# A change to a kernel

A Trainium2 kernel in raw Bass. Each change is traced through the code before it is run; then its result is given, and at the end why.

## The inputs

From the reference program:

~~~python
D_MODEL = 1024
BATCH = 1
SEQ = 256
DEPTH = 2
N_A = DEPTH // 2
N_B = DEPTH - N_A
M_HEADS = 4
M_DQK = 128
M_DV = D_MODEL // M_HEADS
M_CHUNK = 64
M_SPLITS = [M_HEADS * M_DQK, 2 * M_HEADS * M_DQK, 2 * M_HEADS * M_DQK + M_HEADS * M_DV,
            2 * M_HEADS * M_DQK + 2 * M_HEADS * M_DV, 2 * M_HEADS * M_DQK + 2 * M_HEADS * M_DV + M_HEADS]
M_IN = 2 * M_HEADS * M_DQK + 2 * M_HEADS * M_DV + 2 * M_HEADS
A_HEADS = 8
A_DH = D_MODEL // A_HEADS
ROT_DIM = A_DH // 4
ROPE_THETA = 500000.0
MOBA_BLOCK = 256
MOBA_TOPK = 3
Q_BLOCK = 128
D_FF = 2816
CONV_W = 3
EPS = 1e-6
D_CONV = 512
CONV_WIDTH = 31
N_HEADS = 8
D_HEAD_OUT = 64
D_ATTN = N_HEADS * D_HEAD_OUT
D_MIX = D_CONV + D_ATTN
Q_LORA = 256
KV_LORA = 128
N_IDX_HEADS = 8
D_IDX = 64
TOPK_MAX = 256
N_BUCKETS = 32
MAX_DISTANCE = 128
SPLIT_SIZES = (D_CONV, D_CONV, D_CONV, Q_LORA, KV_LORA, D_IDX, N_IDX_HEADS, D_ATTN)
D_IN_PROJ = sum(SPLIT_SIZES)
_drawn_inputs = setup_inputs
def setup_inputs(seed=0):
    out = dict(first_inputs(seed))
    for name, value in second_inputs(seed + 1).items():
        if name != "x":
            out[name + "_2"] = value
    return out
def setup_inputs(seed=0):
    import zlib
    import numpy as np
    out = dict(_drawn_inputs(seed))
    spreads = {}
    factors = {'kv_norm': 3.752,
     'k_norm': 4.663,
     'b_norm': 5.331,
     'b_q_norm': 4.8,
     'f_conv_b': 2.697,
     'conv_b_2': 3.037,
     'conv_ln_b_2': 4.277,
     'conv_ln_g_2': 2.87,
     'q_norm_g_2': 3.891,
     'kv_norm_g_2': 4.371,
     'g_post_2': 2.717}
    for name, (base, spread) in spreads.items():
        noise = np.random.default_rng([zlib.crc32(name.encode()), seed]).standard_normal(out[name].shape)
        drawn = base * np.exp(spread * noise) if base else spread * noise
        out[name] = __import__('jax').numpy.asarray(drawn.astype(out[name].dtype))
    for name, factor in factors.items():
        out[name] = (out[name] * factor).astype(out[name].dtype)
    return out
~~~

## The kernel

This version passes the check below. Parts that the changes do not touch are left out, as marked.

~~~python
from contextlib import ExitStack
import numpy as np
import concourse.bass as bass
from concourse import mybir
F32 = mybir.dt.float32
ALU = mybir.AluOpType
ACT = mybir.ActivationFunctionType
AX = mybir.AxisListType
P = 128
T = 256
TB = T // P
D = 1024
DC = D // P
# ... lines 14 to 18 left out
D_FF = 2816
FF_STEPS = D_FF // 256
DEPTH = 2
D_CONV, TAPS = 512, 31
CC = D_CONV // P
# ... lines 24 to 92 left out
def model(nc, I, out):
    with ExitStack() as ctx:
# ... lines 95 to 97 left out
        def S(name):
            if name not in sems:
                sems[name] = ctx.enter_context(nc.semaphore(name))
            return sems[name]
        ring = sb("ring", [P, RING, 2048])
        fring = sb("fring", [P, 2, 3, 2048])
        work = sb("work", [P, 6 * 2048])
        hT = sb("hT", [P, DC, T])
        xg = sb("xg", [P, DC, T])
# ... lines 107 to 114 left out
        rcol = sb("rcol", [P, TB])
# ... lines 116 to 118 left out
        pb = [ctx.enter_context(nc.psum_tensor(f"bank{i}", [P, 512], F32)) for i in range(8)]
        def W(a, b):
            return work[:, a:b]
        def pc(name, w, at=0):
# ... lines 123 to 126 left out
        def three(ap, n):
            return ap.rearrange("p (a b) -> p a b", a=n)
        ident = pc("ident", P)
        rbc = rstd[:, 0:T]
        rbc2 = rbc.unsqueeze(1).broadcast_to([P, 2, T])
        m_q, m_k = three(W(0, 1024), 4), three(W(1024, 2048), 4)
        m_v = three(W(2048, 4096), TB)
        m_o = three(W(4096, 6144), DC)
        m_num = three(W(6144, 8192), DC)
        m_oc = [W(4096 + 1024 * i, 5120 + 1024 * i).rearrange("p (j c t) -> p j c t", j=2, c=2) for i in range(2)]
        m_gw = W(8192, 8704).rearrange("p (k n) -> p k n", k=DC)
# ... lines 138 to 143 stand in the diff
        SCORE_BANK = (3, 1)
        O_HALF_BANK = ((0, 1), (7, 4))
        NUM_BANK = (4, 5, 2, 3)
        SPREAD_BANK = (4, 5)
        F_BANK = (5, 2)
        K_RAW, V_RAW, O_RAW = (6144, 7168), 6144, (8192, 9216)
        fr1 = fring[:, 1, :, :].rearrange("p a b -> p (a b)")
# ... lines 151 to 153 left out
        m_t = [fring[:, 0, 2, 512 * i:512 * i + 512].rearrange("p (k n) -> p k n", k=4) for i in range(4)]
# ... lines 155 to 162 left out
        a_xq = three(W(0, 2048), DC)
        a_qT = three(W(0, 2048), 8)
        a_kt, a_qt = three(W(2048, 4096), TB), three(W(4096, 6144), TB)
# ... lines 166 to 245 left out
        def slot8(n):
            return slot(n).rearrange("p (k n) -> p k n", k=8)
# ... lines 248 to 273 left out
        ring_count, before = [], []
# ... lines 275 to 279 left out
        def arrived(eng, n):
            eng.wait_ge(S(f"ring{place(n)}"), ring_count[n])
        def product(eng, n):
            eng.wait_ge(S("product"), n + 1)
        OUT_PARTS = (((0, 512), (512, 1024)), ((0, 512), (512, 768), (768, 1024)))
        OUT_BY_ACT = 3
# ... lines 286 to 304 left out
        def _(sp):
# ... lines 306 to 323 left out
            def load_ada(l, k):
                src = I["w_ada_2"][l].rearrange("(k p) n -> p k n", p=P)
                for half in range(2):
                    sp.wait_ge(S("ada_free"), 2 * (8 * l + k) + half + 1)
# ... lines 328 to 330 left out
            def ffn_loads(f):
                sp.wait_ge(S("up_done"), FF_STEPS * f + 1)
# ... lines 333 to 339 left out
            sp.dma_start(ident, I["consts"][:, 0:P]).then_inc(S("ident_in"), 16)
            for n, sems in enumerate((("first_w", "x_in1", "x_in2", "ring0"), ("second_w", "ring1"))):
                w, wide = cut(I["a_w_in"][0], 256 * n), DC // len(sems)
                for m, sem in enumerate(sems):
                    sp.dma_start(slot8(n)[:, wide * m:wide * (m + 1), :], w[:, wide * m:wide * (m + 1), :])                        .then_inc(S(sem), 16)
            for n in (2, 3):
                load(n)
            sp.wait_ge(S("preset"), 3)
            w = I["a_w_in"][0].rearrange("(k p) n -> p k n", p=P)
            sp.dma_start(m_gw[:, :, 0:4], w[:, :, 3072:3076]).then_inc(S("gw_in"), 16)
            sp.dma_start(m_gw[:, :, 32:36], w[:, :, 3076:3080]).then_inc(S("gw_in"), 16)
            sp.dma_start(sml[0:4, 160:161], I["a_b_gates"][0, 0, :].unsqueeze(1)).then_inc(S("gw_in"), 16)
            sp.dma_start(sml[32:36, 160:161], I["a_b_gates"][0, 1, :].unsqueeze(1)).then_inc(S("gw_in"), 16)
# ... lines 353 to 356 left out
            for name, first, r, m in PIECES:
                src = I[name] if name in I else flat[name]
                if name in ("kv_norm", "k_norm"):
                    src = src.rearrange("(c p) -> c p", p=P)
                elif name == "conv_w_2":
                    src = src.rearrange("l j (c p) -> (l j c) p", p=P)
                elif name in I:
                    src = src.rearrange("l (c p) -> (l c) p", p=P)
                elif "conv_w" in name:
                    src = src.rearrange("j c p -> (j c) p")
# ... lines 367 to 373 left out
            product(sp, 11)
# ... lines 375 to 378 left out
                load(n)
            sp.wait_ge(S("rows_out"), 16)
            row = 3 * P + 1
            sp.dma_start(bass.AP(skewed, 0, [[row, P], [P * row, 8], [1, 3 * P]]),
# ... lines 383 to 394 stand in the diff
            for n in range(36, 40):
                load(n)
            sp.wait_ge(S("bias_skewed"), 16)
            for dst, at, wide in ((biasT[:, :, 0:P], 2 * P - 1, P), (biasT[:, :, P:DIAG], P - 1, T)):
                sp.dma_start(dst, bass.AP(skewed, at, [[3 * P, P], [P * row, 8], [1, wide]])).then_inc(S("bias_in"), 16)
            sp.wait_ge(S("down_done"), 2 * FF_STEPS)
            for l in range(DEPTH):
                if l > 0:
                    sp.wait_ge(S("vals_done"), 2 * l)
                sp.dma_start(w_qidx, I["w_qidx_2"][l].rearrange("(k p) n -> p k n", p=P))\
                    .then_inc(S("small_in"), 16)
                sp.dma_start(w_uv, I["w_uv_2"][l].rearrange("h p n -> p h n")).then_inc(S("small_in"), 16)
                for n in (range(40, 48) if l == 0 else range(48, 64)):
                    load(n)
            sp.wait_ge(S("gains_set"), 2)
# ... lines 410 to 412 left out
            sp.wait_ge(S("gain_row_out"), 16)
            sp.dma_start(gain_all, bass.AP(gain_row, 0, [[0, P], [1, D]])).then_inc(S("gain_in"), 16)
            for n, (b, lo, hi) in enumerate((b, lo, hi) for b in range(TB) for lo, hi in OUT_PARTS[b]):
                if n != OUT_BY_ACT:
                    sp.wait_ge(S("out_ready"), n + 1)
                    sp.dma_start(out[0, P * b:P * (b + 1), lo:hi], h_tok[:, b, lo:hi]).then_inc(S("stored"), 16)
            sp.wait_ge(S("stored"), 80)
# ... lines 420 to 426 left out
        def _(act):
            done = [0]
            def link(ins):
                done[0] = done[0] + 1
                ins.then_inc(S("act_step"), 1)
                return done[0]
            def after(n):
                act.wait_ge(S("act_step"), n)
# ... lines 435 to 437 left out
            def guess(nn, tmp, dst):
                if nn >= 1:
                    act.wait_ge(S("rstd_done"), nn)
                nc.scalar.activation(dst, tmp, ACT.Exp, scale=-0.5).then_inc(S("guess_done"), 1)
# ... lines 442 to 479 left out
            def first_out(u, dst, bank):
                act.wait_ge(S("three_done"), u + 1)
                nc.scalar.activation(dst, bank, ACT.Copy).then_inc(S("p1_out"), 1)
# ... lines 483 to 494 left out
            act.dma_start(scratch.ap(), work[0:8, 11904:12288]).then_inc(S("rows_out"), 16)
            def v_first_out(p):
                if p == 1:
                    act.wait_ge(S("m_raw"), 3)
                first_out(2 + p, W(V_RAW + 1536, V_RAW + 1792), pb[V_BANK[p][0]][:, T * p:T * (p + 1)])
            def v_scaled(p):
                act.wait_ge(S("m_raw"), 3 + p)
                act.wait_ge(S("rcol_done"), 1)
                raw = W(V_RAW, V_RAW + 1024).rearrange("p (j b n) -> p j b n", j=2, b=TB)
                for b in range(TB):
                    nc.scalar.activation(three(m_v[:, b, 512 * p:512 * p + 512], 2), raw[:, :, b, :],
                                         ACT.Copy, scale=rcol[:, b:b + 1]).then_inc(S("m_v_out"), 1)
# ... lines 507 to 523 left out
            def numer(h):
                act.wait_ge(S("m_num_done"), h + 1)
                bank = three(pb[NUM_BANK[h]][:, :], 2)
                nc.scalar.activation(m_num[:, 2 * h:2 * h + 2, :], bank, ACT.Copy).then_inc(S("m_num_out"), 1)
# ... lines 528 to 551 left out
            o_sigmoid(2)
            o_first_out(3)
            o_sigmoid(3)
            def ffn(f):
# ... lines 556 to 562 stand in the diff
                    for v in range(2):
                        for c in range(2):
                            n = 22 * v + 2 * i + c
                            nc.scalar.activation(f_t[v][:, c, :], f_u[:, v, c, 0:T], ACT.Identity,
                                                 bias=col(f"f_conv_b{f}", n),
                                                 scale=col(f"f_conv_w{f}", n)).then_inc(S("tap0_done"), 1)
# ... lines 569 to 571 left out
                g0 = FF_STEPS * f
# ... lines 573 to 578 left out
                step(g0 + FF_STEPS - 1, FF_STEPS - 1, (g0 + FF_STEPS - 1) % 2)
            squares(1)
            root(2, 2, 2, pb[0][:, 0:T], D)
            tables(SILU)
            nc.scalar.activation(cact[:, :], cols[:, COLS["c_2"][0]:COLS["c_2"][0] + 8], ACT.Silu)\
                .then_inc(S("cact_done"), 1)
# ... lines 585 to 591 stand in the diff
                for b in range(TB):
                    c = 256 * (s % 4)
                    nc.scalar.activation(dst[:, b, c:c + 256], pb[banks[s]][:, 256 * b:256 * b + 256],
                                         ACT.Copy, scale=rcol[:, b:b + 1]).then_inc(S("tok_out"), 1)
            def head_squares(i):
                act.wait_ge(S("tok_out"), 8 * (i + 1))
                if i == 0:
                    act.wait_ge(S("rows_out"), 16)
                if i == 1:
                    act.wait_ge(S("rot_done"), 1)
                src = (a_kt, a_qt)[i]
# ... lines 603 to 614 stand in the diff
            for i, dst in ((0, a_kT), (1, a_qT)):
# ... lines 616 to 622 stand in the diff
                    if gate is not None:
                        gate(n)
                    if n < 8:
                        h = 8 * a + n
                        act.wait_ge(S("max_done"), h + 1)
                        for b, (x, y) in enumerate(((0, P), (P, DIAG))):
                            at = 136 + 2 * (n % 2) + b
                            nc.scalar.activation(p_sb[n % 2][:, x:y], sc_sb[n % 2][:, x:y], ACT.Exp,
                                                 scale=-1.0, bias=sml[:, at:at + 1],
                                                 accum_out=sml[:, at + 4:at + 5])\
                                .then_inc(S("exp_done"), 1)
                    if 1 <= n < 9:
                        h = 8 * a + n - 1
                        act.wait_ge(S("p_turned"), h + 1)
                        nc.scalar.activation(pt_sb[(n - 1) % 2], pb[2 + (n - 1) % 2][:, 0:DIAG], ACT.Copy)\
# ... lines 638 to 651 left out
            def attend(l):
                tables(LN_EXP)
                for n in range(9):
                    if n >= 1:
                        act.wait_ge(S("recip_done"), 8 * l + n)
                        for b, (x, y) in enumerate(((0, P), (P, DIAG))):
                            at = 144 + 2 * ((n - 1) % 2) + b
                            ins = nc.scalar.activation(p_sb[(n - 1) % 2][:, x:y], p_sb[(n - 1) % 2][:, x:y], ACT.Copy,
                                                       scale=sml[:, at:at + 1])
                        ins.then_inc(S("p_ready"), 1)
                    if n < 8:
                        h = 8 * (1 + l) + n
                        act.wait_ge(S("max_done"), h + 1)
                        for b, (x, y) in enumerate(((0, P), (P, DIAG))):
                            at = 136 + 2 * (n % 2) + b
                            nc.scalar.activation(p_sb[n % 2][:, x:y], sc_sb[n % 2][:, x:y], ACT.Exp,
                                                 scale=-1.0, bias=sml[:, at:at + 1],
# ... lines 669 to 680 left out
            def layer(l):
                tables(LN_EXP)
                for m in range(4):
                    act.wait_ge(S("h_ready"), 4 * (4 + l) + m + 1)
                    nc.scalar.activation(xr[:, 2 * m + 1, 0:T], hT[:, 2 * m + 1, :], ACT.Copy,
                                         scale=gains[l][0][:, 2 * m + 1:2 * m + 2]).then_inc(S("xr_odd"), 1)
# ... lines 687 to 693 left out
                def tap0(c):
# ... lines 695 to 697 left out
                    nc.scalar.activation(b_y[:, c, :], b_a[:, c, 0:T], ACT.Identity,
                                         bias=col("conv_b_2", 4 * l + c),
                                         scale=col("conv_w_2", 124 * l + c)).then_inc(S("conv0_done"), 1)
# ... lines 701 to 778 left out
                for b in range(TB):
                    for j in range(2):
                        if l == b == j == 1:
# ... lines 782 to 789 left out
                            after(link(nc.scalar.activation(sml[:, 7:8], sml[:, 16:17], ACT.Ln,
                                                            scale=1.0 / D, bias=sml[:, 17:18])))
# ... lines 792 to 801 left out
                        if j == 1:
# ... lines 803 to 806 left out
                            after(link(nc.scalar.activation(sml[:, 6 + b:7 + b], sml[:, 2 + b:3 + b], ACT.Ln,
                                                            scale=1.0 / D, bias=sml[:, 4 + b:5 + b])))
# ... lines 809 to 815 left out
            lo, hi = OUT_PARTS[1][OUT_BY_ACT - 2]
            act.dma_start(out[0, P:T, lo:hi], h_tok[:, 1, lo:hi]).then_inc(S("stored"), 16)
        @block.tensor
        def _(pe):
# ... lines 820 to 830 left out
            def token(n, bank, x, x_ready=None):
                arrived(pe, n)
                for b in range(TB):
                    for k in range(DC):
                        if b == 0 and x_ready is not None:
                            x_ready(k)
                        last = mm(bank[:, T * b:T * (b + 1)], x[:, k, P * b:P * (b + 1)], slot8(n)[:, k, :],
                                  start=(k == 0), stop=(k == DC - 1))
                last.then_inc(S("product"), 1)
# ... lines 840 to 846 left out
            def xg_ready(base):
# ... lines 848 to 886 left out
            x11, x12, x21, x22 = xg[:, 0:4, 0:P], xg[:, 0:4, P:T], xg[:, 4:8, 0:P], xg[:, 4:8, P:T]
            def factors(p, i):
                val, gate = [slot8(n) for n in M_PAIRS[p]]
                return ((val[:, 0:4], x11), (val[:, 4:8], x21), (m_s2[p % 2], m_t[1]), (m_s1[p % 2], m_t[0]),
                        (gate[:, 0:4], m_t[2]), (m_sl[p % 2], x22), (gate[:, 4:8], m_t[3]))[i]
            def by_features(p, c, banks, which):
                for i in which:
                    w, x = factors(p, i)
                    dst = pb[banks[0]][:, P * i:P * i + P] if i < 3 else pb[banks[1]][:, P * (i - 3):P * (i - 2)]
# ... lines 896 to 939 left out
            first, second, third, fourth = [pb[i] for i in V_BANK[0]]
# ... lines 941 to 972 left out
            first, second, third, fourth = [pb[i] for i in V_BANK[1]]
# ... lines 974 to 1018 left out
            def gate_half(u):
# ... lines 1020 to 1022 left out
                if u >= 2:
                    pe.wait_ge(S("m_raw"), 3 + u)
# ... lines 1025 to 1028 left out
                by_features(p, c, O_HALF_BANK[c], (2,)).then_inc(S("three_done"), 1)
# ... lines 1030 to 1035 left out
                else:
                    last.then_inc(S("product"), 2)
# ... lines 1038 to 1046 left out
            pe.wait_ge(S("m_raw"), 7)
# ... lines 1048 to 1053 left out
            last.then_inc(S("product"), 1)
# ... lines 1055 to 1063 left out
            def ffn(f, nth):
                g0 = FF_STEPS * f
                def up_plain(g, par, turn, x_ready, between):
                    pe.wait_ge(S(f"f_up{par}"), 32 * turn)
                    for j in range(2):
                        w = fring[:, par, j, :].rearrange("p (k n) -> p k n", k=8)
                        for c in range(2):
                            for k in range(DC):
                                if j == 0 and c == 0:
                                    x_ready(k)
                                if j == 0 and c == 1 and k == 4:
                                    between()
                                last = mm(pb[6 + j][:, T * c:T * (c + 1)], w[:, k, P * c:P * (c + 1)],
# ... lines 1077 to 1083 stand in the diff
                            pe.wait_ge(S("u_ready"), g)
                        if first and c == 0:
                            pe.wait_ge(S("x_s_ready"), f + 1)
                        one, two = pb[4 + 2 * c], pb[5 + 2 * c]
                        for bank, at, w, x in ((one, 0, val[:, 0:4], x_s[:, 0:4, 0:P]),
                                               (one, 1, val[:, 4:8], x_s[:, 4:8, 0:P]),
                                               (one, 2, s_2[par], t_x[1]),
                                               (two, 0, s_1[par], t_x[0]),
                                               (two, 1, gate[:, 0:4], t_x[2]),
# ... lines 1093 to 1099 stand in the diff
                            if bank is one and at == 2:
                                last.then_inc(S("three_done"), 1)
                        last.then_inc(S("seven_done" if c == 0 else "up_done"), 1)
                def down(g, par, turn, first=False, end=False):
                    pe.wait_ge(S(f"f_down{par}"), 16 * turn)
                    pe.wait_ge(S("act_ready"), g + 1)
                    w = fring[:, par, 2, :].rearrange("p (k n) -> p k n", k=2)
                    for k in range(2):
                        for m in range(DC):
                            last = mm(pb[m // 2][:, T * (m % 2):T * (m % 2 + 1)], w[:, k, P * m:P * (m + 1)],
                                      f_act[:, par, T * k:T * (k + 1)],
                                      start=(first and k == 0 and m % 2 == 0), stop=(end and k == 1),
# ... lines 1112 to 1114 left out
                    last.then_inc(S("down_done"), 1)
# ... lines 1116 to 1124 left out
                g = g0 + FF_STEPS - 1
# ... lines 1126 to 1130 left out
                    turn_ada(f, m)
                down(g, g % 2, g // 2 + 1, end=True)
                for m in (4, 5):
                    turn_ada(f, m)
# ... lines 1135 to 1144 stand in the diff
                        mm(bank[:, 0:P], q[:, n, 0:P], k(n)[:, 0:P], start=True, stop=True)
                        mm(bank[:, P:DIAG], q[:, n, P:T], k(n)[:, 0:T], start=True, stop=True)\
                            .then_inc(S("scores_done"), 1)
                    if between is not None and n > 0:
                        between(n)
# ... lines 1150 to 1158 left out
                    if n >= 2:
                        h = 8 * a + n - 2
                        pe.wait_ge(S("tok_out"), 2 * (9 + (n - 2) // 2))
# ... lines 1162 to 1169 left out
            token(16, pb[0], xg, x_ready=xg_ready(16))
            pe.wait_ge(S("mod_red"), 4)
            ss(3, pb[7][:, 0:T])
            token(17, pb[1], xg)
# ... lines 1174 to 1223 stand in the diff
                    for c in range(2):
                        last = mm(pb[0][:, T * c:T * (c + 1)], slot8(28)[:, k, P * c:P * (c + 1)], a_oT[:, k, :],
                                  start=(k == 0 and c == 0), stop=(k == DC - 1), skip_group_check=True)
                return last
            attention(0, a_qT, lambda h: a_kT[:, h, :], lambda b, h: a_v[:, b, A_DH * h:A_DH * (h + 1)], values)
            heads_out((6, 7)).then_inc(S("product"), 1)
# ... lines 1230 to 1233 left out
            def layer(l):
# ... lines 1235 to 1240 left out
                def glu(load, i, between):
                    x, wide = (xr, T + 1) if i == 0 else (xg, T)
                    arrived(pe, load)
                    for c in range(2):
# ... lines 1245 to 1259 left out
                        else:
                            last.then_inc(S("product"), 1)
# ... lines 1262 to 1270 left out
                        last.then_inc(S("gate_half" if c == 0 else "product"), 1)
# ... lines 1272 to 1425 left out
                feat(n + 11, pb[0], b_z, w=w_pw2, nk=CC, at=0, last_of_slot=False,
                     x_ready=lambda k: pe.wait_ge(S("zs_done"), CC * l + k + 1)).then_inc(S("pw2_first"), 1)
# ... lines 1428 to 1453 left out
        def _(dve):
            v = nc.vector
            done = [0, 0]
            def link(ins):
                ins.then_inc(S("dve_step"), 1)
                done[1] += 1
                return done[0] + done[1]
            def after(n):
                dve.wait_ge(S("dve_step"), n)
            def then(ins):
                after(link(ins))
# ... lines 1465 to 1480 left out
            def gained(k, dst, name, sem, at=0, pairs=range(4)):
                for c in range(2 * pairs[0], 2 * pairs[-1] + 2):
                    if c % 2 == 0:
                        dve.wait_ge(S("h_ready"), 4 * k + c // 2 + 1)
                    v.tensor_scalar(dst[:, c, :], hT[:, c, :], col(name, at + c), None, ALU.mult)\
                        .then_inc(S(sem), 1)
# ... lines 1487 to 1493 left out
            def s_forms(par, turn):
                dve.wait_ge(S(f"f_up{par}"), 32 * turn)
                val, gate = [fring[:, par, j, :].rearrange("p (k n) -> p k n", k=8) for j in range(2)]
# ... lines 1497 to 1501 left out
                v.tensor_tensor(s_last[par], val[:, 4:8], s_2[par], ALU.subtract).then_inc(S("s_ready"), 1)
# ... lines 1503 to 1512 left out
            def m_sums_of(p):
                val, gate = [slot8(n) for n in M_PAIRS[p]]
# ... lines 1515 to 1518 left out
                s1, s2, sl = m_s1[p % 2], m_s2[p % 2], m_sl[p % 2]
# ... lines 1520 to 1524 left out
                v.tensor_tensor(sl, val[:, 4:8], s2, ALU.subtract).then_inc(S("s_ready"), 1)
            def halves_out(u, at, banks, all_done):
                one, two = pb[banks[0]], pb[banks[1]]
                p1, u2, u43 = W(at + 512, at + 640), W(at + 640, at + 768), three(W(at + 768, at + 1024), 2)
# ... lines 1529 to 1540 left out
            def v_out(p):
                first, second, third, fourth = [pb[i] for i in V_BANK[p]]
                at = V_RAW
                p1, u2, u43 = W(at + 1536, at + 1792), W(at + 1792, at + 2048), three(W(at + 1024, at + 1536), 2)
# ... lines 1545 to 1557 left out
            x11, x12, x21, x22 = xg[:, 0:4, 0:P], xg[:, 0:4, P:T], xg[:, 4:8, 0:P], xg[:, 4:8, P:T]
# ... lines 1559 to 1563 left out
            v.tensor_tensor(m_t[3], x21, m_t[1], ALU.subtract).then_inc(S("t_ready"), 1)
# ... lines 1565 to 1582 left out
            v.tensor_copy(rcol[:, 1:2], pb[2][:, P:P + 1]).then_inc(S("rcol_done"), 1)
# ... lines 1584 to 1589 left out
            for a in (0, 32):
                r, odd = rows[a:a + 4, 0, :], rows[a:a + 4, 7, :]
                v.tensor_tensor(r, pb[7][a:a + 4, T:2 * T], rstd[a:a + 4, 0:T], ALU.mult)
                ins = v.tensor_tensor(odd, pb[7][64 + a:68 + a, T:2 * T], rstd[64 + a:68 + a, 0:T], ALU.mult)
# ... lines 1594 to 1611 left out
            def m_decay(h):
                dve.wait_ge(S("m_spread"), h // 2 + 1)
                src = pb[SPREAD_BANK[h // 2]][:, T * (h % 2):T * (h % 2 + 1)]
# ... lines 1615 to 1664 left out
            def m_scaled(h):
# ... lines 1666 to 1668 left out
                src = pb[F_BANK[h // 2]][:, T * (h % 2):T * (h % 2 + 1)].unsqueeze(1).broadcast_to([P, 2, T])
                return link(v.tensor_tensor(x, x, src, ALU.mult))
            def m_gated(chunks, scaled, gates):
                after(scaled)
                dve.wait_ge(S("m_o_gate"), gates)
                for c in chunks:
                    ins = v.scalar_tensor_tensor(m_y[:, c, :], m_num[:, c, :], col("a_h_norm", c), m_o[:, c, :],
# ... lines 1676 to 1701 left out
            def raw(l, m):
# ... lines 1703 to 1712 left out
            def ffn(f, nth, nn):
# ... lines 1714 to 1717 left out
                for c in range(DC):
                    ins = v.scalar_tensor_tensor(x_s[:, c, :], hT[:, c, :], col("f_norm", DC * f + c), rbc,
# ... lines 1720 to 1722 left out
                x11, x12, x21, x22 = x_s[:, 0:4, 0:P], x_s[:, 0:4, P:T], x_s[:, 4:8, 0:P], x_s[:, 4:8, P:T]
                n = link(v.tensor_tensor(t_x[0], x12, x11, ALU.subtract))
                v.tensor_tensor(t_x[2], x22, x12, ALU.subtract)
                after(n)
                then(v.tensor_tensor(t_x[1], x22, t_x[0], ALU.subtract))
                v.tensor_tensor(t_x[3], x21, t_x[1], ALU.subtract).then_inc(S("t_ready"), 1)
                def plain_out(g):
                    dve.wait_ge(S("up_done"), g + 1)
                    for q in range(2):
                        ins = v.tensor_tensor(f_u[:, q, :, 2:2 + T], three(pb[6 + q][:, :], 2), rbc2, ALU.mult)
                    ins.then_inc(S("u_ready"), 1)
                def products_out(g):
# ... lines 1735 to 1741 stand in the diff
                        if c == 0:
                            dve.wait_ge(S("seven_done"), 3 + g - f)
                        else:
                            dve.wait_ge(S("up_done"), g + 1)
                        after(n)
                        then(v.tensor_tensor(f_u43[c], f_u2[c].unsqueeze(1).broadcast_to([P, 2, P]),
                                             three(two[:, 0:2 * P], 2), ALU.add))
                        v.tensor_tensor(spaced(at + P, 516 - P), f_u43[c], three(two[:, 2 * P:4 * P], 2), ALU.add)
                        ins = v.tensor_tensor(f_u[:, 1, c, 2 + P:2 + T], f_u43[c][:, 1, :], two[:, 0:P], ALU.add)
                    ins.then_inc(S("u_ready"), 1)
                def step(g, i, par, ada=None, plain=False, turn=None):
                    if turn is not None:
# ... lines 1754 to 1759 left out
                    for tap in (1, 2):
                        marks = [] if tap == 1 else marks
                        new = []
                        for q in (1, 0):
                            for c in range(2):
# ... lines 1765 to 1769 left out
                                ins = v.scalar_tensor_tensor(f_t[q][:, c, :], f_u[:, q, c, tap:tap + T],
# ... lines 1771 to 1778 left out
                    if ada is not None:
                        for half in range(2):
# ... lines 1781 to 1783 left out
                            ins = v.scalar_tensor_tensor(acc, f_ada[:, half, :], k, acc, ALU.mult, ALU.add)
# ... lines 1785 to 1788 left out
                    if not isinstance(g, int) or g >= 2:
                        dve.wait_ge(S("down_done"), g - 1)
# ... lines 1791 to 1812 left out
                if f == 1:
                    v.memset(rstd[:, T:T + 1], 1.0)
                    v.tensor_copy(xr[:, :, T:T + 1], mod[:, 0, 0:DC].unsqueeze(2))
                for m in range(4):
                    if m < 3:
                        dve.wait_ge(S("out_bank"), 3 * f + m + 1)
                    else:
                        dve.wait_ge(S("down_done"), g0 + FF_STEPS)
                    add_pair(m, pb[m])
                    if f == 0:
                        gained(2, xg, "kv_norm", "xg_ready", pairs=[m])
                    else:
                        raw(0, m)
# ... lines 1826 to 1841 stand in the diff
                v.tensor_scalar(sml[:, 0:16], sml[:, 0:16], 1.0 / A_DH, EPS, ALU.mult, ALU.add)\
                    .then_inc(S("ms_done"), 1)
                dve.wait_ge(S("ms_done"), 2 + i)
                dve.wait_ge(S("guess_done"), nn + 1)
# ... lines 1846 to 1848 left out
                then(v.tensor_tensor(xh, xh, y16.unsqueeze(2).broadcast_to([P, 16, A_DH]), ALU.mult))
                gain = sml[:, 64 + 32 * i:96 + 32 * i].unsqueeze(1).broadcast_to([P, 16, ROT])
                then(v.tensor_tensor(xh[:, :, 0:ROT], xh[:, :, 0:ROT], gain, ALU.mult))
                x4 = x.rearrange("p b (h d) -> p b h d", d=A_DH)
                cos, sin = [pc(name, TB * HALF).rearrange("p (b d) -> p b d", b=TB) for name in ("cos", "sin")]
                for b in range(TB):
# ... lines 1855 to 1896 left out
            def layer(l):
# ... lines 1898 to 1951 left out
                for c in range(2):
                    ins = v.scalar_tensor_tensor(b_cqn[:, c, :], b_cq[:, c, :], col("q_norm_g_2", 2 * l + c), rbc,
# ... lines 1954 to 1973 left out
                for r, heads in enumerate(IDX_ORDER):
# ... lines 1975 to 1978 left out
                    for i, h in enumerate(heads):
# ... lines 1980 to 1986 left out
                        ins = v.scalar_tensor_tensor(acc, relu[r % 2][:, wide * i:wide * (i + 1)],
# ... lines 1988 to 2075 left out
                for b in range(TB):
# ... lines 2077 to 2080 left out
                    if l == b == 1:
# ... lines 2082 to 2089 left out
                        for m, bank in enumerate((pb[MIX_BANK[1][1]], pb[LAST_BANK])):
# ... lines 2091 to 2094 left out
                            ins = v.tensor_tensor(b_ytok[:, 1, at:at + T], bank[:, 0:T], gain_all[:, at:at + T], ALU.mult)
# ... lines 2096 to 2152 left out
~~~

## The check

Each version is built for the chip and then run in the instruction-level simulator with its race detector on. The run must end, and the outputs must be finite and agree with the reference within bounds. A version can fail by a data race, a semaphore race, a deadlock, NaN or inf, wrong values, a read of memory that it has not written, or a refusal by the build. The simulator fills memory that was never written with NaN and refuses most reads of bytes that still belong to an earlier tile. The race detector takes semaphore waits and drains, with what follows from them, as order. Queue order serves between TensorE's matmuls and transposes, except in the row-tile case below; on another engine it does not order a compute instruction's write after an earlier compute instruction's read, whatever the distance. It also counts as data races, when nothing orders them, two engines on one PSUM bank and 32-partition quadrant, reads included; two matmuls from different row tiles of one tiling mode into one bank and quadrant; and two Pool instructions in which different Q7 cores both read or both write the same 16 partitions, the cores being counted from each operand's start partition. A wait on an engine's compute instruction covers its earlier compute instructions. Most reads of SBUF or PSUM bytes last written under another tensor's name are refused, padding included.

## Change 1, to the kernel above

~~~diff
--- before.py
+++ after.py
@@ -138,6 +138,16 @@
         m_e = [W(8704, 9088), W(9088, 9472), lny[:, 0:384], nwt[:, 0:384]]
         m_pt = [W(9472 + 384 * i, 9856 + 384 * i) for i in range(2)]
         m_y = three(W(0, 2048), DC)
+        A_PAIRS = ((18, 19), (20, 21), (22, 23))
+        A_BANK = ((6, 2, 3, 4), (6, 5, 0, 1), (7, 2, 3, 4))
+        A_FIRST = ((0, T), (T, 2 * T), (0, T))
+        A_TURN_BANK = (5, 2, 3, 4)
+        A_RAW = 10240
+        a_all = fring[:, :, :, :].rearrange("p a b c -> p (a b c)")
+        a_s1, a_s2, a_sl = [[a_all[:, 3072 * i + 1024 * j:3072 * i + 1024 * j + 1024].rearrange("p (k n) -> p k n", k=4)
+                             for i in range(2)] for j in range(3)]
+        a_t = [[a_all[:, 6144 + 2048 * i + 512 * j:6656 + 2048 * i + 512 * j].rearrange("p (k n) -> p k n", k=4)
+                for j in range(4)] for i in range(2)]
         M_PAIRS = ((2, 3), (4, 5), (6, 7), (8, 9), (10, 11))
         K_BANK = ((2, 3), (4, 5))
         V_BANK = ((6, 4, 5, 3), (6, 2, 0, 7))
@@ -383,12 +393,14 @@
                          bass.AP(scratch, 0, [[0, P], [3 * P, 8], [1, 3 * P]])).then_inc(S("bias_skewed"), 16)
             ffn_loads(0)
             sp.wait_ge(S("up_done"), FF_STEPS)
-            for n in range(20, 24):
+            for n in range(20, 28):
                 load(n)
+            product(sp, 23)
+            sp.wait_ge(S("tok_out"), 16)
             for i in (0, 1):
                 load_up(1, i, 1 - i)
                 load_down(1, i, 1 - i)
-            for n in range(24, 36):
+            for n in range(28, 36):
                 load(n)
             ffn_loads(1)
             sp.wait_ge(S("up_done"), 2 * FF_STEPS)
@@ -556,7 +568,7 @@
                 def step(g, i, par, plain=False):
                     if not plain:
                         for c in range(2):
-                            act.wait_ge(S("three_done"), 8 + 2 * (g - 1 - f) + c + 1)
+                            act.wait_ge(S("three_done"), 8 + 3 * f + 2 * (g - 1 - f) + c + 1)
                             nc.scalar.activation(f_p1[c], pb[4 + 2 * c][:, 0:P], ACT.Copy).then_inc(S("p1_out"), 1)
                     act.wait_ge(S("u_ready"), g + 1)
                     act.wait_ge(S("act_ready"), g)
@@ -585,7 +597,7 @@
             ffn(0)
             squares(2)
             root(3, 3, 3, pb[7][:, 0:T], D)
-            banks = [0, 1, 2, 3, 4, 5, 6, 0, 1, 2, 6, 7]
+            banks = {0: 0, 1: 1, 8: 0, 9: 1, 10: 6, 11: 7}
             def rows_out(s):
                 product(act, 16 + s)
                 dst = (a_kt, a_qt, a_v)[s // 4]
@@ -603,12 +615,28 @@
                 nc.scalar.activation(a_sq, src.rearrange("p a b -> p (a b)"), ACT.Square)\
                     .then_inc(S("hsq_done"), 1)
                 root_of_ms(4 + i, sml[:, 0:16], sml[:, 16:32], sml[:, 32:48])
+            def pair_out(i):
+                if i > 0:
+                    act.wait_ge(S("m_raw"), 8 + i)
+                lo, hi = A_FIRST[i]
+                first_out(28 + i, a_all[:, A_RAW + 1536:A_RAW + 1792], pb[A_BANK[i][0]][:, lo:hi])
+            def pair_scaled(i):
+                act.wait_ge(S("m_raw"), 9 + i)
+                raw = a_all[:, A_RAW:A_RAW + 1024].rearrange("p (j b n) -> p j b n", j=2, b=TB)
+                dst, at = ((a_kt, 512), (a_qt, 0), (a_qt, 512))[i]
+                for b in range(TB):
+                    nc.scalar.activation(three(dst[:, b, at:at + 512], 2), raw[:, :, b, :],
+                                         ACT.Copy, scale=rcol[:, b:b + 1]).then_inc(S("tok_out"), 2)
             act.wait_ge(S("rcol_done"), 2)
-            for s in range(4):
-                rows_out(s)
+            rows_out(0)
+            rows_out(1)
+            pair_out(0)
+            pair_scaled(0)
             head_squares(0)
-            for s in range(4, 8):
-                rows_out(s)
+            pair_out(1)
+            pair_scaled(1)
+            pair_out(2)
+            pair_scaled(2)
             head_squares(1)
             for s in (8, 9):
                 rows_out(s)
@@ -616,7 +644,7 @@
                 for m in range(4):
                     act.wait_ge(S("a_turned"), 4 * i + m + 1)
                     nc.scalar.activation(dst[:, 2 * m:2 * m + 2, :],
-                                         three(pb[(5, 6, 7, 0, 1, 2, 3, 4)[4 * i + m]][:, :], 2),
+                                         three(pb[A_TURN_BANK[m]][:, :], 2),
                                          ACT.Copy, scale=sml[:, 128 + i:129 + i]).then_inc(S("turn_out"), 1)
             def attention(a, oT, gate=None):
                 for n in range(10):
@@ -1077,7 +1105,7 @@
                                           xg[:, k, :], start=(k == 0), stop=(k == DC - 1))
                     last.then_inc(S("up_done"), 1)
                 def up(g, par, first=False):
-                    pe.wait_ge(S("s_ready"), 5 + g - f)
+                    pe.wait_ge(S("s_ready"), 5 + 3 * f + g - f)
                     val, gate = [fring[:, par, j, :].rearrange("p (k n) -> p k n", k=8) for j in range(2)]
                     for c in range(2):
                         if c == 1 or not first:
@@ -1093,7 +1121,7 @@
                                                (two, 2, s_last[par], x_s[:, 4:8, P:T]),
                                                (two, 3, gate[:, 4:8], t_x[3])):
                             if first and c == 0 and x is t_x[1]:
-                                pe.wait_ge(S("t_ready"), f + 2)
+                                pe.wait_ge(S("t_ready"), 3 * f + 2)
                             for k in range(4):
                                 last = mm(bank[:, P * at:P * (at + 1)], w[:, k, P * c:P * (c + 1)], x[:, k, :],
                                           start=(k == 0), stop=(k == 3))
@@ -1135,10 +1163,10 @@
             ffn(0, 1)
             def attention(a, q, k, v, between=None):
                 for n in range(10):
-                    if between is not None and n == 0:
-                        between(n)
                     if n < 8:
                         h = 8 * a + n
+                        if n < 2:
+                            pe.wait_ge(S("turn_out"), 5)
                         if n >= 2:
                             pe.wait_ge(S("max_done"), h - 1)
                         bank = pb[n % 2]
@@ -1174,50 +1202,79 @@
             pe.wait_ge(S("mod_red"), 6)
             pe.wait_ge(S("rstd_done"), 4)
             token_rstd(pb[7])
-            token(18, pb[2], xg)
-            token(19, pb[3], xg)
-            token(20, pb[4], a_xq, x_ready=lambda k: pe.wait_ge(S("xq_ready"), k + 1))
-            token(21, pb[5], a_xq)
-            token(22, pb[6], a_xq)
-            for s, bank in ((7, 0), (8, 1), (9, 2)):
-                pe.wait_ge(S("tok_out"), 2 * (s - 7) + 2)
-                token(16 + s, pb[bank], a_xq if s == 7 else xg)
-            for i, src in ((0, a_kt), (1, a_qt)):
+            def pair_of(i, waits, ready):
+                val, gate = [slot8(n) for n in A_PAIRS[i]]
+                x, t = (xg, a_t[0]) if i == 0 else (a_xq, a_t[1])
+                x11, x12, x21, x22 = x[:, 0:4, 0:P], x[:, 0:4, P:T], x[:, 4:8, 0:P], x[:, 4:8, P:T]
+                factors = ((val[:, 0:4], x11), (val[:, 4:8], x21), (a_s2[i % 2], t[1]), (a_s1[i % 2], t[0]),
+                           (gate[:, 0:4], t[2]), (a_sl[i % 2], x22), (gate[:, 4:8], t[3]))
+                first, second, third, fourth = [pb[n] for n in A_BANK[i]]
+                lo, hi = A_FIRST[i]
+                places = (first[:, lo:hi], second[:, 0:T], second[:, T:2 * T], third[:, 0:T], third[:, T:2 * T],
+                          fourth[:, 0:T], fourth[:, T:2 * T])
+                for n in (0, 1, 6, 2, 3, 4, 5):
+                    if n in (0, 6):
+                        arrived(pe, A_PAIRS[i][n // 6])
+                    if n == 1:
+                        waits()
+                    if n == 6:
+                        pe.wait_ge(S("t_ready"), 3 if i == 0 else 4)
+                    if n == 2:
+                        pe.wait_ge(S("s_ready"), 16 + i)
+                    w, x = factors[n]
+                    for k in range(4):
+                        last = mm(places[n], x[:, k, :], w[:, k, :], start=(k == 0), stop=(k == 3))
+                    if n == 2:
+                        last.then_inc(S("three_done"), 1)
+                last.then_inc(S("product"), 2)
+            pair_of(0, lambda: None, None)
+            pe.wait_ge(S("xq_ready"), 8)
+            pe.wait_ge(S("p1_out"), 29)
+            pair_of(1, lambda: pe.wait_ge(S("tok_out"), 4), None)
+            pe.wait_ge(S("rcol_done"), 2)
+            pair_of(2, lambda: pe.wait_ge(S("m_raw"), 9), None)
+            pe.wait_ge(S("m_raw"), 10)
+            token(24, pb[0], xg)
+            token(25, pb[1], xg)
+            def turn_heads(i, src):
                 pe.wait_ge(S("rot_done"), i + 1)
                 for m in range(4):
                     if i == 0 and m == 0:
-                        pe.wait_ge(S("tok_out"), 16)
-                        pe.wait_ge(S("rcol_done"), 2)
-                    if i == 1 and m == 0:
-                        pe.wait_ge(S("tok_out"), 20)
-                    bank = pb[(5, 6, 7, 0, 1, 2, 3, 4)[4 * i + m]]
+                        pe.wait_ge(S("m_raw"), 11)
+                    if i == 1:
+                        pe.wait_ge(S("turn_out"), m + 1)
                     for c in range(2):
                         for b in range(TB):
                             h = 2 * m + c
-                            last = nc.tensor.transpose(bank[:, T * c + P * b:T * c + P * (b + 1)],
+                            last = nc.tensor.transpose(pb[A_TURN_BANK[m]][:, T * c + P * b:T * c + P * (b + 1)],
                                                        src[:, b, P * h:P * (h + 1)], ident)
                     last.then_inc(S("a_turned"), 1)
             def values(n):
                 if n == 0:
                     arrived(pe, 26)
-                    pe.wait_ge(S("turn_out"), 3)
+                    pe.wait_ge(S("p1_out"), 30)
                 for q in ((0, 1) if n == 0 else (n + 1,) if n < 7 else ()):
                     i, b, half = q // 4, q // 2 % 2, q % 2
                     if q == 4:
                         arrived(pe, 27)
+                        pe.wait_ge(S("p1_out"), 31)
                     for k in range(4 * half, 4 * half + 4):
                         last = mm(pb[6 + i][:, T * b:T * (b + 1)], xg[:, k, P * b:P * (b + 1)],
                                   slot8(26 + i)[:, k, :], start=(k == 0), stop=(k == DC - 1),
                                   skip_group_check=True)
                     if q % 4 == 3:
                         last.then_inc(S("product"), 1)
-                if n == 0:
+                if n == 1:
                     pe.wait_ge(S("turn_out"), 8)
                 if n == 7:
                     arrived(pe, 28)
                     pe.wait_ge(S("max_done"), 7)
                 if n >= 7:
                     heads_out(((0, 1), (2, 3, 4), (5,))[n - 7])
+            turn_heads(0, a_kt)
+            values(0)
+            turn_heads(1, a_qt)
+            pe.wait_ge(S("tok_out"), 20)
             def heads_out(ks):
                 for k in ks:
                     pe.wait_ge(S("o_out"), k + 1)
@@ -1735,7 +1792,7 @@
                     for c in range(2):
                         one, two = pb[4 + 2 * c], pb[5 + 2 * c]
                         at = 8192 + 258 * c + 2
-                        dve.wait_ge(S("p1_out"), 8 + 2 * (g - 1 - f) + c + 1)
+                        dve.wait_ge(S("p1_out"), 8 + 3 * f + 2 * (g - 1 - f) + c + 1)
                         n = link(v.tensor_tensor(spaced(at, f_quads[c] - at),
                                                  f_p1[c].unsqueeze(1).broadcast_to([P, 2, P]),
                                                  three(one[:, P:3 * P], 2), ALU.add))
@@ -1826,16 +1883,63 @@
                 if f == 0:
                     modulation(f, 4, 6)
             ffn(0, 1, 2)
+            def x_terms(x, t):
+                x11, x12, x21, x22 = x[:, 0:4, 0:P], x[:, 0:4, P:T], x[:, 4:8, 0:P], x[:, 4:8, P:T]
+                n = link(v.tensor_tensor(t[0], x12, x11, ALU.subtract))
+                v.tensor_tensor(t[2], x22, x12, ALU.subtract)
+                after(n)
+                then(v.tensor_tensor(t[1], x22, t[0], ALU.subtract))
+                v.tensor_tensor(t[3], x21, t[1], ALU.subtract).then_inc(S("t_ready"), 1)
+            def weight_terms(i):
+                for n in A_PAIRS[i]:
+                    arrived(dve, n)
+                if i == 2:
+                    product(dve, 19)
+                val, gate = [slot8(n) for n in A_PAIRS[i]]
+                s1, s2, sl = a_s1[i % 2], a_s2[i % 2], a_sl[i % 2]
+                n = link(v.tensor_tensor(s1, gate[:, 0:4], gate[:, 4:8], ALU.add))
+                v.tensor_tensor(gate[:, 0:4], val[:, 0:4], gate[:, 0:4], ALU.subtract)
+                after(n)
+                n = link(v.tensor_tensor(s2, s1, val[:, 0:4], ALU.subtract))
+                after(n)
+                v.tensor_tensor(sl, val[:, 4:8], s2, ALU.subtract).then_inc(S("s_ready"), 1)
+            def pair_sums(i):
+                first, second, third, fourth = [pb[n] for n in A_BANK[i]]
+                p1, u2 = [a_all[:, A_RAW + c:A_RAW + c + T] for c in (1536, 1792)]
+                u43 = three(a_all[:, A_RAW + 1024:A_RAW + 1536], 2)
+                dve.wait_ge(S("p1_out"), 29 + i)
+                if i > 0:
+                    dve.wait_ge(S("tok_out"), 4 + 4 * i)
+                one = link(v.tensor_tensor(a_all[:, A_RAW:A_RAW + T], p1, second[:, 0:T], ALU.add))
+                two = link(v.tensor_tensor(u2, p1, second[:, T:2 * T], ALU.add))
+                product(dve, A_PAIRS[i][1])
+                after(two)
+                then(v.tensor_tensor(u43, u2.unsqueeze(1).broadcast_to([P, 2, T]), three(third[:, :], 2), ALU.add))
+                v.tensor_tensor(three(a_all[:, A_RAW + T:A_RAW + 3 * T], 2), u43, three(fourth[:, :], 2), ALU.add)
+                v.tensor_tensor(a_all[:, A_RAW + 3 * T:A_RAW + 4 * T], u43[:, 1, :], third[:, 0:T], ALU.add)\
+                    .then_inc(S("m_raw"), 1)
             residual_norm(2)
-            gained(2, a_xq, "b_norm", "xq_ready")
+            dve.wait_ge(S("down_done"), FF_STEPS)
+            dve.wait_ge(S("xg_ready"), 24)
+            x_terms(xg, a_t[0])
             mean_square(3, pb[7][:, 0:T], ms[:, 0:T], D)
             newton(3, ms[:, 0:T], rbc, nwt[:, 0:T])
+            weight_terms(0)
             dve.wait_ge(S("rcol_turned"), 2)
             v.tensor_copy(rcol[:, 0:1], pb[7][:, 0:1])
             v.tensor_copy(rcol[:, 1:2], pb[7][:, P:P + 1]).then_inc(S("rcol_done"), 1)
+            gained(2, a_xq, "b_norm", "xq_ready")
+            dve.wait_ge(S("xq_ready"), DC)
+            x_terms(a_xq, a_t[1])
+            weight_terms(1)
+            pair_sums(0)
+            weight_terms(2)
             dve.wait_ge(S("gbc_in"), 32)
             for i, x in ((0, a_kt), (1, a_qt)):
                 nn = 4 + i
+                if i == 1:
+                    pair_sums(1)
+                    pair_sums(2)
                 dve.wait_ge(S("hsq_done"), i + 1)
                 y16 = sml[:, 32:48]
                 then(v.tensor_reduce(sml[:, 0:16], a_sq.rearrange("p (h d) -> p h d", d=A_DH), AX.X, ALU.add))
~~~

### Trace

1. The diff, hunk by hunk.
 - Setup: A_PAIRS, A_BANK, A_FIRST, A_TURN_BANK, and views `a_s1/a_s2/a_sl/a_t` and A_RAW over all of `fring`.
 - SP: ring loads 20..27 come first, then waits `product(sp, 23)` and `tok_out` 16, then the fring loads for ffn 1.
 - ACT ffn `step`: `three_done` threshold gains 3f.
 - ACT rows: `banks` becomes a dict; `pair_out` and `pair_scaled` are added; turn banks change.
 - PE ffn: `s_ready` gains 3f, `t_ready` becomes 3f+2.
 - PE attention: `turn_out` 5 for n < 2; n = 0 no longer calls `between`.
 - PE middle: `pair_of` replaces tokens 18..23; `turn_heads` is added; waits in `values` move.
 - DVE ffn: `p1_out` threshold gains 3f.
 - DVE middle: `x_terms`, `weight_terms` and `pair_sums` are added, and `gained` for a_xq moves later.

2. Space. `fring` holds 2·3·2048 = 12288 columns. The s forms take 0..3072 and 3072..6144, a_t takes 6144..8192 and 8192..10240, and raw takes 10240..12288 (10240+1792+256 = 12288). Nothing overlaps, and no SBUF is added.

3. Does the algebra hold? With V, G the halves of the two slots: t0 = x12−x11, t2 = x22−x12, t1 = x22−t0, t3 = x21−t1; s1 = G1+G2, G1 becomes V1−G1, s2 = s1−V1, sl = V2−s2. The sums give V1x11+V2x21, U4+P3, U3−P4 and U3+P5. In raw order these are (val,b0), (val,b1), (gate,b0), (gate,b1), matching `"p (j b n)"`. Destinations a_kt 512, a_qt 0 and a_qt 512 match slots 18..23. The values are right if the reads happen in order.

4. Counts. `three_done` and `p1_out` stand at 8+20 = 28 after ffn 0; the pairs make 31; ffn 1 at g=12, c=0 waits 8+3+20+1 = 32. `s_ready` is 15, then 16..18, then 5+3+11 = 19 for g=12. `t_ready` runs 2, 3, 4, then 5 = 3+2. `product` runs 18, 20, 22, 24, 25, 26. `tok_out` runs 4, 8, 12, 16, 20. `m_raw` starts from 8, as `pe.wait_ge(S("m_raw"), 7)` and four o units after two v units indicate; the pairs make 9, 10, 11. All agree.

5. Fring reuse. DVE waits `down_done` FF_STEPS before `x_terms`, so ffn 0's reads and writes of fring are over. SP reloads after `product` 24 and `tok_out` 16, which follows the last raw read by `pair_scaled(2)`. Closed.

6. Banks. Pair 0 uses 6, 2, 3, 4. Pair 1 uses 6 upper half, 5, 0, 1; `p1_out` 29 orders ACT's read of pb6 before it, and `tok_out` 4 covers pb0 and pb1. Pair 2 uses 7, 2, 3, 4, with `rcol_done` 2 for pb7 and `m_raw` 9 for the rest. Token 24 into pb0 waits `m_raw` 10. Turns wait `m_raw` 11, then `turn_out` m+1 for i = 1. `values` waits `p1_out` 30 for pb6 and 31 for pb7. Every seven-product group finishes before the next opens in its bank, so clearing has_written bits does no harm. No conflict found.

7. Could the engines wait in a ring? PE's token 24 needs `m_raw` 10, from `pair_sums(1)`, which follows DVE's i = 0 head work. That needs `hsq_done` 1, from ACT after `tok_out` 8, which `rows_out(0)`, `rows_out(1)` and pair 0 supply. `weight_terms(2)` needs `product` 20, also pair 0, and slots 22 and 23, which precede 24..27 in SP order. No ring of waits shows.

8. `pair_sums` hazards. u2 and the first raw block are written side by side, and `after(two)` covers both. u43 is followed by `then`. In trip i = 1, u43 is rewritten after `p1_out` 30, whose ACT instruction waited for `m_raw` 9, covering the old reads. Raw is rewritten after `tok_out` 8 and 12. Closed.

9. `x_terms`: t0 is linked, t2 writes a separate piece and reads only x, then `after(n)` stands before t1 and a `then` before t3. No write lands on anything an unwaited instruction reads.

10. `weight_terms` resembles that pattern. Is its second instruction also independent? The lines are:
 `n = link(v.tensor_tensor(s1, gate[:, 0:4], gate[:, 4:8], ALU.add))`
 `v.tensor_tensor(gate[:, 0:4], val[:, 0:4], gate[:, 0:4], ALU.subtract)`
 `after(n)`
 The first reads gate[:, 0:4]. The second writes those same 1024 columns of slot 19. The wait on the first's `dve_step` comes only after the second has been issued. No wait on another semaphore stands between them. This is a write after an earlier read on the Vector queue, and the check says queue order on an engine other than TensorE does not order that at any distance. The Trainium skill's Vector engine page likewise says the DRAIN between Vector ops is a start-to-start gap, not a data-visibility fence.

11. Can an earlier wait cover it? `arrived(dve, 18)` and `arrived(dve, 19)` precede both instructions and say nothing of the first one's reads. The later `after(n)` orders only s2. The second instruction's own read and write of gate are within one instruction and do not matter. The pair stays unordered on every trip: i = 0 on slot 19, i = 1 on slot 21, i = 2 on slot 23. The bodies of `s_forms` and `m_sums_of` are left out, so their placing of the wait cannot be compared.

12. Remaining places. `heads_out` is defined after `values(0)`, but n = 0 never calls it. a_qT overwrites a_xq only after turn_heads(1), behind PE's pairs. The attention banks are behind `tok_out` 20, and later turns are behind `turn_out` 8 at n = 1.

13. Weighing: counts, banks and algebra close. The unordered overwrite of gate[:, 0:4] occurs in the first call of `weight_terms`, independent of schedule. The forecast is a data race, found by the detector although the values would probably be right.

Verdict before the run: it fails with a data race (chance of passing: 10 in 100).

### Result

The version passed the check. It also gave the right result on a Trainium2 chip.

## Why change 1 passed

A near version failed with a data race:

~~~text
RaceCondition: Single-core race (core 0)
WRITE(fring) without proper synchronization with prior op READ(fring) which is DVE instruction #503, but this WRITE is only synchronized with DVE instructions through #473. The current op is SDMA packets on HWDGE queue of SP (qSPDynamicHW) engines 0,1,2,3,4,5,6,7,8,9,10,11,12,13,14,15 (#114 on engine 0).
Prior Instruction I-5262 : DVE TensorTensor out=[dt.float32@fring_set+11008:[[12288, 128], [1, 256]]] in=[dt.float32@fring_set+11520:[[12288, 128], [1, 256]], dt.float32@bank3_set:[[512, 128], [1, 256]]] op=AluOpType.add  update:S[m_raw]++1
[cut]
~~~

From that version to this one:

~~~diff
--- before.py
+++ after.py
@@ -396,4 +396,6 @@
             for n in range(20, 28):
                 load(n)
+            product(sp, 23)
+            sp.wait_ge(S("tok_out"), 16)
             for i in (0, 1):
                 load_up(1, i, 1 - i)
~~~

The most exposed place is the refill of `fring` for the second feed-forward block, because `a_s1`, `a_sl`, `a_t` and the raw area borrow that tensor. SP now waits `product(sp, 23)`, that is `product` at 24, so all the PE products of the three pairs are done. It also waits `tok_out` at 16: 4 from `rows_out(0)` and `rows_out(1)`, then 4 per `pair_scaled`. `pair_scaled(2)` first waits `m_raw` at 11, so DVE's last `pair_sums` and ACT's reads of the raw block are finished too.

The near version lacks those two added lines. Its message names an SP DMA writing `fring` against a DVE add that reads `fring` at 11520 and bank3, writes 11008 and increments `m_raw`. These are 10240+1024+256 and 10240+768, the final add of `pair_sums`. Bank3 fits trips 0 and 2, and the message does not say which; trip 2 is likely.

The rule comes from the check and the message: a DMA write must be ordered, by a semaphore wait or a drain with what follows from them, after a compute engine's earlier reads of those bytes. The skill's ordering rule likewise leaves engines unsynchronized without a semaphore.

The DVE overwrite of `gate[:, 0:4]` was accepted by the detector. The second instruction reads those bytes itself, which likely replaces the earlier read in the detector's record; no run isolates this.

The trace in hindsight. Step 10 went wrong, and steps 11 and 13 rested on it. It took `v.tensor_tensor(gate[:, 0:4], val[:, 0:4], gate[:, 0:4], ALU.subtract)` after the read in `s1` as a certain race. The stated rule on queue order does favour that reading, yet the run reported nothing. Step 11 set aside the second instruction's own read of the same bytes without testing whether it mattered.

The skill passage was also misapplied. Its measured failures are reads of freshly written data; this is a write after a read. The Vector page draws the DRAIN after the last input is consumed, but also says an unheld instruction starts earlier, so it proves neither danger nor safety here. The chip result was right, which is one observation and not a guarantee.

Step 5 did name the `tok_out` wait that closed the real `fring` risk. It left out the link `act.wait_ge(S("m_raw"), 9 + i)`, which at i = 2 carries DVE's completion to SP. The remaining counts, such as `tok_out` 4, 8, 12, 16, 20, recount correctly.

To carry over. When a change borrows a DMA target buffer as scratch, follow the refill's waits back to the last reader on every engine. Before calling an in-place Vector update after another read a certain race, separate write-after-read from the measured stale-read case and note when the second instruction itself reads the bytes.
